# A change to a kernel

A Trainium2 kernel in Tile. Each change is traced through the code before it is run; then its result is given, and at the end why.

## The reference

~~~python
import numpy as np
def setup_inputs():
    batch, heads, seq, dim = 8, 12, 512, 64
    return {
        "Q": np.random.randn(batch, heads, seq, dim).astype(np.float32),
        "K": np.random.randn(batch, heads, seq, dim).astype(np.float32),
        "V": np.random.randn(batch, heads, seq, dim).astype(np.float32),
    }
def reference(Q: np.ndarray, K: np.ndarray, V: np.ndarray) -> np.ndarray:
    Q_feat = np.maximum(0, Q)
    K_feat = np.maximum(0, K)
    KV = np.einsum('bhkd,bhkv->bhdv', K_feat, V)
    K_sum = np.sum(K_feat, axis=2)
    numerator = np.einsum('bhqd,bhdv->bhqv', Q_feat, KV)
    denominator = np.einsum('bhqd,bhd->bhq', Q_feat, K_sum)
    return (numerator / (denominator[:, :, :, None] + 1e-10)).astype(np.float32)
import numpy as _np_drawn
_drawn = setup_inputs
def setup_inputs():
    _np_drawn.random.seed(103631162)
    return _drawn()
~~~

## The kernel

This version passes the check below.

~~~python
from concourse import mybir
import concourse.bass as bass
import concourse.tile as tile
def kernel_body(
    tc: tile.TileContext,
    Q: bass.AP,
    K: bass.AP,
    V: bass.AP,
    out: bass.AP,
):
    nc = tc.nc
    B, H, S, D = Q.shape
    assert D == 64
    P = 128
    D1, D4 = D + 1, D + 4
    R = S * 4 // P
    RQ = 2 * R
    U = RQ // 2
    NO = B * H // 8
    assert NO * 8 == B * H and R == 16
    RING = 6
    NOUT = 11
    RUNS = (1,) * 11
    fp32 = mybir.dt.float32
    bf16 = mybir.dt.bfloat16
    Act = mybir.ActivationFunctionType
    Alu = mybir.AluOpType
    PE, PL, VE, AC, SP = nc.tensor, nc.gpsimd, nc.vector, nc.scalar, nc.sync
    def view(X):
        return X.rearrange("b h s d -> (b h s d)").rearrange("(n p f) -> n p f", p=P, f=RQ * D)
    Qr, Kr, Vr, Or = view(Q), view(K), view(V), view(out)
    def sb(name, shape, dt):
        return nc.alloc_sbuf_tensor(name, shape, dt)[:]
    handles = []
    def sems(*names):
        new = [nc.alloc_semaphore(n) for n in names]
        handles.extend(new)
        return new
    ident = sb("ident", [P, P], bf16)
    ident32 = sb("ident32", [P, P], fp32)
    mask_k = sb("mask_k", [P, 2], fp32)
    mask_v = sb("mask_v", [P, 2], fp32)
    mask_h = sb("mask_h", [P, 8, 2], fp32)
    k_all = sb("k_all", [P, RING, RQ, D], bf16)
    v_all = sb("v_all", [P, RING, RQ, D], bf16)
    q_all = sb("q_all", [P, RING + 1, U * P], bf16)
    o_all = sb("o_all", [P, NOUT, RQ, D], fp32)
    o_sb = [o_all[:, i] for i in range(NOUT)]
    k8, v8 = o_sb[0], o_sb[1]
    q_sb = sb("q_sb", [P, U, P], bf16)
    qt_sb = sb("qt_sb", [P, U, P], bf16)
    kf = [sb(f"kf{i}", [P, R, 2, D], bf16) for i in range(2)]
    vo_all = sb("vo", [P, 2, R, 2, D4], bf16)
    vo = [vo_all[:, i] for i in range(2)]
    kvd = sb("kvd", [P, 8, 2 * D1], bf16)
    ot = sb("ot", [P, U, 8, 16], fp32)
    own = sb("own", [P, U, 8, 2], fp32)
    den = sb("den", [P, RQ], fp32)
    rec = [sb(f"rec{i}", [P, RQ], fp32) for i in range(2)]
    ps_kv = nc.alloc_psum_tensor("ps_kv", [P, 2, 512], fp32)[:]
    ps_q = [nc.alloc_psum_tensor(f"ps_q{i}", [P, 512], fp32)[:] for i in range(2)]
    ps_o = [nc.alloc_psum_tensor(f"ps_o{i}", [P, 1024], fp32)[:] for i in range(2)]
    ps_den = ps_q[1][:, 0:256].rearrange("p (u h c) -> p u h c", u=U, h=8)
    ALL, LAST = sems("all", "last")
    GONE, = sems("gone")
    ID, STG, PR0, PR1, DEN, NRM0, NRM1, DV = sems(
        "id", "stg", "pr0", "pr1", "den", "nrm0", "nrm1", "dv")
    VC, KVD, OT = sems("vc", "kvd", "ot")
    CQ0, CQ1, CK0, CK1, CB0, CB1, CD, CO0, CO1 = sems(
        "cq0", "cq1", "ck0", "ck1", "cb0", "cb1", "cd", "co0", "co1")
    landed = {}
    stored = sems("st0") * 2 + [ALL] * (NO - 4) + [LAST] * 2
    def land(name):
        landed[name], = sems(name)
        return landed[name]
    PE.addr_align(256, offset=0, max_nops=0)
    for eng, to, X, c in ((SP, k8, Kr, "k0"), (AC, v8, Vr, "v0")):
        d = eng.dma_start(out=to.rearrange("p r d -> p (r d)"), in_=X[0]).then_inc(land(c), 16)
        tc.no_tile_sem_insts.add(d.ins.name)
    tc.close()
    tc.compile()
    PL.addr_align(128, offset=112, max_nops=0)
    VE.addr_align(128, offset=120, max_nops=0)
    PL.dma_start(out=q_all[:, RING], in_=Qr[0], single_packet=True).then_inc(land("q0"), 16)
    run_of = {0: 0}
    def slot(o):
        return (o - 1) % RING if o > 0 else RING
    def load(o, n):
        last, to = o + n - 1 - RING, slot(o)
        for X, tile_, c, freed in ((Kr, k_all, "k", PR1), (Vr, v_all, "v", VC), (Qr, q_all, "q", None)):
            if last > 0 and freed:
                PL.wait_ge(freed, last + 1)
            t = tile_ if c == "q" else tile_.rearrange("p n r d -> p n (r d)")
            PL.dma_start(out=t[:, to:to + n], in_=X[o:o + n].rearrange("n p f -> p n f"),
                         single_packet=True).then_inc(land(f"{c}{o}"), 16)
        for i in range(o, o + n):
            run_of[i] = o
    def buf(o):
        return (o + 1) % NOUT
    def store(eng, o):
        eng.wait_ge(NRM1, o + 2)
        eng.dma_start(out=Or[o], in_=o_sb[buf(o)].rearrange("p r d -> p (r d)")).then_inc(stored[o], 16)
    def store_pair(o):
        PL.wait_ge(NRM1, o + 3)
        PL.dma_start(out=Or[o:o + 2].rearrange("n p f -> p n f"),
                     in_=o_all[:, buf(o):buf(o) + 2].rearrange("p n r d -> p n (r d)"),
                     single_packet=True).then_inc(stored[o], 16)
    PL.memset(ident, 0.0).then_inc(ID, 1)
    PL.wait_ge(ID, 1)
    PL.affine_select(out=ident, in_=ident, compare_op=Alu.not_equal, fill=1.0, base=0,
                     pattern=[[-1, P]], channel_multiplier=1).then_inc(ID, 1)
    o = 1
    for n in RUNS:
        load(o, n)
        o += n
    assert o == NO
    for i in range(0, NO - 2, 2):
        store_pair(i)
    PL.sem_inc(GONE, 1)
    for i in range(NO - 2, NO):
        store(SP, i)
    seen = set()
    def arrived(eng, c, o):
        s = landed[f"{c}{run_of[o]}"]
        if (eng.engine, s.num) not in seen:
            seen.add((eng.engine, s.num))
            eng.wait_ge(s, 16)
    def back(j):
        for v in range(8):
            t = PE.transpose(ps_o[j][:, P * v:P * v + P], ot[:, 8 * j + v].rearrange("p h c -> p (h c)"), ident32)
        t.then_inc((CB0, CB1)[j], 1)
    def into(i):
        PE.wait_ge(STG, i)
        for j in range(2):
            if j:
                PE.wait_ge(DEN, i)
            dst = ps_q[j].bitcast(bf16).rearrange("p (u f) -> p u f", u=U // 2)
            for u in range(U // 2):
                if j and u == U // 2 - 1:
                    PE.wait_ge(VC, i)
                t = PE.transpose(dst[:, u], q_sb[:, j * (U // 2) + u], ident)
            t.then_inc((CQ0, CQ1)[j], 1)
        for g in range(2):
            PE.wait_ge((PR0, PR1)[g], i)
            for r in range(R):
                for half in range(2):
                    rows = slice(64 * half, 64 * half + 64)
                    t = PE.matmul(ps_kv[:, half, 0:2 * (D + 2)].rearrange("p (t d) -> p t d", t=2),
                                  kf[g][rows, r].rearrange("p s d -> p (s d)"), vo[g][rows, r, :, 1:D4 - 1],
                                  start=(g == 0 and r == 0), stop=(g == 1 and r == R - 1), skip_group_check=True)
            t.then_inc((CK0, CK1)[g], 1)
    def turn(i):
        with PE.If(i < NO + 1):
            into(i)
        PE.wait_ge(OT, i)
        back(0)
        back(1)
        PE.wait_ge(KVD, i)
        for u in range(U):
            t = PE.matmul(ps_den[:, u], qt_sb[:, u], kvd[:, :, 0:2 * D1:2 * D1 - 1],
                          start=True, stop=True, skip_group_check=True)
        t.then_inc(CD, 1)
        q = qt_sb.rearrange("p u (h c) -> p u h c", h=8)
        for j in range(2):
            PE.wait_ge((NRM0, NRM1)[j], i)
            ps = ps_o[j].rearrange("p (h u c) -> p h u c", h=4, u=U)
            for h in range(4):
                t = PE.matmul(ps[:, h], kvd[:, 4 * j + h, 1:2 * D + 1], q[:, :, 4 * j + h, :],
                              start=True, stop=True, skip_group_check=True)
            t.then_inc((CO0, CO1)[j], 1)
    with PE.Fori(1, NO + 2) as i:
        turn(i)
    def v_rows(o, g):
        rows = slice(R * g, R * g + R)
        return v_all[:, slot(o), rows] if o > 0 else v8[:, rows]
    def k_rows(o, g):
        rows = slice(R * g, R * g + R)
        return k_all[:, slot(o), rows] if o > 0 else k8[:, rows]
    def v_scalar(o):
        arrived(AC, "v", o)
        if o == 0:
            AC.wait_ge(ID, 5)
        AC.activation(vo[0][:, :, 1, 2:D + 2], v_rows(o, 0), Act.Copy, scale=mask_v[:, 1:2]).then_inc(VC, 1)
    v_scalar(0)
    for o in range(NO):
        for j in range(2):
            AC.wait_ge((CQ0, CQ1)[j], o + 1)
            AC.activation(qt_sb[:, j * (U // 2):(j + 1) * (U // 2)],
                          ps_q[j].bitcast(bf16).rearrange("p (u f) -> p u f", u=U // 2), Act.Relu)
        AC.wait_ge(CK1, o + 1)
        for s in range(2):
            for c in range(2):
                t = AC.copy(
                    kvd[64 * c:64 * c + 64, s::2, c * D1:c * D1 + D1].rearrange("p (g t) d -> p g t d", t=2),
                    ps_kv[64 * s:64 * s + 64, :, 0:2 * (D + 2)].rearrange(
                        "p g (t d) -> p g t d", t=2)[:, :, :, c:c + D1])
        t.then_inc(KVD, 1)
        if o + 1 < NO:
            v_scalar(o + 1)
        for j in range(2):
            AC.wait_ge((CO0, CO1)[j], o + 1)
            t = AC.copy(ot[:, :, 4 * j:4 * j + 4],
                        ps_o[j].rearrange("p (h u c) -> p u h c", h=4, u=U))
        t.then_inc(OT, 1)
    AC.wait_ge(KVD, NO)
    AC.wait_ge(DEN, NO + 1)
    AC.sem_inc(KVD, 1)
    def prep(o, g):
        arrived(VE, "k", o)
        for s in range(2):
            VE.tensor_scalar(kf[g][:, :, s, :], k_rows(o, g), scalar1=0.0,
                             scalar2=mask_k[:, s:s + 1], op0=Alu.max, op1=Alu.mult)
        arrived(VE, "v", o)
        for t in range(1 + g):
            if t and o:
                VE.wait_ge(DV, 2 * o + DV0)
            x = VE.tensor_scalar(vo[g][:, :, t, 2:D + 2], v_rows(o, g), scalar1=mask_v[:, t:t + 1],
                                 scalar2=None, op0=Alu.mult)
        x.then_inc((PR0, PR1)[g], 1)
    def stage(o):
        arrived(VE, "q", o)
        VE.tensor_copy(q_sb.rearrange("p u f -> p (u f)"), q_all[:, slot(o)]).then_inc(STG, 1)
    def norm(o):
        dst = o_sb[buf(o)]
        if o >= NOUT:
            VE.wait_ge(stored[o - NOUT], 16)
        if o == NO - 1:
            VE.wait_ge(DV, 2 * o + 2 + DV0)
        if o == 0:
            VE.wait_ge(VC, 1)
        for j in range(2):
            rs = slice(R * j, R * j + R)
            VE.wait_ge((CB0, CB1)[j], o + 2)
            VE.tensor_tensor(dst[:, rs], ps_o[j].rearrange("p (r d) -> p r d", d=D),
                             rec[o % 2][:, rs].unsqueeze(2).to_broadcast([P, R, D]),
                             op=Alu.mult).then_inc((NRM0, NRM1)[j], 1)
    def denominators(o):
        VE.wait_ge(CD, o + 1)
        VE.scalar_tensor_tensor(
            own.rearrange("p u h c -> p u (h c)"), ps_den.rearrange("p u h c -> p u (h c)"), 1e-10,
            mask_h.rearrange("p h c -> p (h c)").unsqueeze(1).to_broadcast([P, U, 16]),
            op0=Alu.add, op1=Alu.mult).then_inc(DEN, 1)
        VE.wait_ge(DEN, o + 2)
        VE.tensor_reduce(out=den.rearrange("p (u c) -> p u c", c=2), in_=own.rearrange("p u h c -> p u c h"),
                         op=Alu.add, axis=mybir.AxisListType.X).then_inc(DV, 1)
        VE.wait_ge(DV, 2 * o + 1 + DV0)
        VE.reciprocal(rec[o % 2], den).then_inc(DV, 1)
    VE.memset(kvd.rearrange("p h d -> p (h d)").bitcast(fp32), 0.0).then_inc(DEN, 1)
    VE.memset(ot.rearrange("p u h c -> p (u h c)"), 0.0).then_inc(OT, 1)
    VE.wait_ge(ID, 2)
    VE.tensor_copy(ident32, ident).then_inc(ID, 1)
    VE.wait_ge(ID, 3)
    VE.tensor_reduce(out=mask_v, in_=ident32.rearrange("p (a t b) -> p t a b", a=2, t=2),
                     op=Alu.add, axis=mybir.AxisListType.XY).then_inc(ID, 1)
    VE.tensor_reduce(out=mask_k, in_=ident32.rearrange("p (t s b) -> p s t b", t=4, s=2),
                     op=Alu.add, axis=mybir.AxisListType.XY).then_inc(NRM0, 1)
    VE.tensor_reduce(out=mask_h, in_=ident32.rearrange("p (h b) -> p h b", h=8).unsqueeze(2).to_broadcast([P, 8, 2, 16]),
                     op=Alu.add, axis=mybir.AxisListType.X).then_inc(NRM1, 1)
    VE.wait_ge(ID, 4)
    VE.tensor_copy(vo_all.rearrange("p g r t d -> p (g r) t d")[:, :, :, 1:D4 - 1][:, :, :, 0:D + 2:D1],
                   mask_v.unsqueeze(1).unsqueeze(3).to_broadcast([P, 2 * R, 2, 2])).then_inc(ID, 1)
    DV0 = 0
    VE.wait_ge(ID, 5)
    prep(0, 0)
    prep(0, 1)
    stage(0)
    for o in range(NO):
        if o + 1 < NO:
            VE.wait_ge(CK0, o + 1)
            prep(o + 1, 0)
            stage(o + 1)
        if o > 0:
            norm(o - 1)
        denominators(o)
        if o + 1 < NO:
            prep(o + 1, 1)
    norm(NO - 1)
    SP.wait_ge(CO1, NO + 1)
    SP.wait_ge(GONE, 1)
    used = sorted(s.num for s in handles if s.num not in (ALL.num, LAST.num))
    assert used == list(range(used[0], used[-1] + 1))
    SP.sem_clear(range(used[0], used[-1] + 1))
    SP.wait_ge(ALL, 16 * (NO - 4) // 2)
    SP.wait_ge(LAST, 32)
    SP.sem_clear(range(ALL.num, LAST.num + 1))
_INS = ['Q', 'K', 'V']
_OUTS = [((8, 12, 512, 64), 'float32')]
def kernel(**inputs):
    import numpy as _np
    import concourse.bacc as _bacc
    import concourse.tile as _tile
    from concourse import mybir as _mybir
    from concourse.bass_utils import run_bass_kernel_spmd as _run
    nc = _bacc.Bacc("TRN2", target_bir_lowering=False, num_devices=1)
    arrays, args = {}, []
    for name in _INS:
        a = _np.ascontiguousarray(inputs[name])
        if a.dtype.kind in "iu":
            a = a.astype(_np.int64)
        arrays[f"in_{name}_dram"] = a
        args.append(nc.dram_tensor(f"in_{name}_dram", a.shape, _mybir.dt.from_np(a.dtype), kind="ExternalInput").ap())
    for i, (shape, dtype) in enumerate(_OUTS):
        dt = _mybir.dt.from_np(_np.dtype(dtype))
        args.append(nc.dram_tensor(f"out_{i}_dram", shape, dt, kind="ExternalOutput").ap())
    with _tile.TileContext(nc) as tc:
        kernel_body(tc, *args)
    r = _run(nc, [arrays], core_ids=[0])
    got = tuple(r.results[0][f"out_{i}_dram"] for i in range(len(_OUTS)))
    return got[0]
~~~

## The check

Each version is built for the chip and then run in the instruction-level simulator with its race detector on. The run must end, and the outputs must be finite and agree with the reference within bounds. A version can fail by a data race, a semaphore race, a deadlock, NaN or inf, wrong values, a read of memory that it has not written, or a refusal by the build. The simulator fills memory that was never written with NaN and refuses most reads of bytes that still belong to an earlier tile. Tile gives a tile its slot at its first write; tiles of one tag take their slots in the order in which the code first writes them, while other ready work may be reordered; a deadlock over slots is found when the kernel is built. The race detector takes semaphore waits and drains, with what follows from them, as order. Queue order serves between TensorE's matmuls and transposes, except in the row-tile case below; on another engine it does not order a compute instruction's write after an earlier compute instruction's read, whatever the distance. It also counts as data races, when nothing orders them, two engines on one PSUM bank and 32-partition quadrant, reads included; two matmuls from different row tiles of one tiling mode into one bank and quadrant; and two Pool instructions in which different Q7 cores both read or both write the same 16 partitions, the cores being counted from each operand's start partition. A wait on an engine's compute instruction covers its earlier compute instructions. Most reads of SBUF or PSUM bytes last written under another tensor's name are refused, padding included.

## Change 1, to the kernel above

~~~diff
--- before.py
+++ after.py
@@ -98,10 +98,10 @@
     def buf(o):
         return (o + 1) % NOUT
     def store(eng, o):
-        eng.wait_ge(NRM1, o + 2)
+        eng.wait_ge(NRM1, o + 3)
         eng.dma_start(out=Or[o], in_=o_sb[buf(o)].rearrange("p r d -> p (r d)")).then_inc(stored[o], 16)
     def store_pair(o):
-        PL.wait_ge(NRM1, o + 3)
+        PL.wait_ge(NRM1, o + 4)
         PL.dma_start(out=Or[o:o + 2].rearrange("n p f -> p n f"),
                      in_=o_all[:, buf(o):buf(o) + 2].rearrange("p n r d -> p n (r d)"),
                      single_packet=True).then_inc(stored[o], 16)
@@ -150,11 +150,6 @@
                                   start=(g == 0 and r == 0), stop=(g == 1 and r == R - 1), skip_group_check=True)
             t.then_inc((CK0, CK1)[g], 1)
     def turn(i):
-        with PE.If(i < NO + 1):
-            into(i)
-        PE.wait_ge(OT, i)
-        back(0)
-        back(1)
         PE.wait_ge(KVD, i)
         for u in range(U):
             t = PE.matmul(ps_den[:, u], qt_sb[:, u], kvd[:, :, 0:2 * D1:2 * D1 - 1],
@@ -168,6 +163,11 @@
                 t = PE.matmul(ps[:, h], kvd[:, 4 * j + h, 1:2 * D + 1], q[:, :, 4 * j + h, :],
                               start=True, stop=True, skip_group_check=True)
             t.then_inc((CO0, CO1)[j], 1)
+        with PE.If(i < NO + 1):
+            into(i)
+        PE.wait_ge(OT, i)
+        back(0)
+        back(1)
     with PE.Fori(1, NO + 2) as i:
         turn(i)
     def v_rows(o, g):
@@ -179,7 +179,7 @@
     def v_scalar(o):
         arrived(AC, "v", o)
         if o == 0:
-            AC.wait_ge(ID, 5)
+            AC.wait_ge(ID, 4)
         AC.activation(vo[0][:, :, 1, 2:D + 2], v_rows(o, 0), Act.Copy, scale=mask_v[:, 1:2]).then_inc(VC, 1)
     v_scalar(0)
     for o in range(NO):
@@ -198,13 +198,10 @@
         if o + 1 < NO:
             v_scalar(o + 1)
         for j in range(2):
-            AC.wait_ge((CO0, CO1)[j], o + 1)
+            AC.wait_ge((CO0, CO1)[j], o + 2)
             t = AC.copy(ot[:, :, 4 * j:4 * j + 4],
                         ps_o[j].rearrange("p (h u c) -> p u h c", h=4, u=U))
         t.then_inc(OT, 1)
-    AC.wait_ge(KVD, NO)
-    AC.wait_ge(DEN, NO + 1)
-    AC.sem_inc(KVD, 1)
     def prep(o, g):
         arrived(VE, "k", o)
         for s in range(2):
@@ -235,7 +232,7 @@
                              rec[o % 2][:, rs].unsqueeze(2).to_broadcast([P, R, D]),
                              op=Alu.mult).then_inc((NRM0, NRM1)[j], 1)
     def denominators(o):
-        VE.wait_ge(CD, o + 1)
+        VE.wait_ge(CD, o + 2)
         VE.scalar_tensor_tensor(
             own.rearrange("p u h c -> p u (h c)"), ps_den.rearrange("p u h c -> p u (h c)"), 1e-10,
             mask_h.rearrange("p h c -> p (h c)").unsqueeze(1).to_broadcast([P, U, 16]),
@@ -245,22 +242,22 @@
                          op=Alu.add, axis=mybir.AxisListType.X).then_inc(DV, 1)
         VE.wait_ge(DV, 2 * o + 1 + DV0)
         VE.reciprocal(rec[o % 2], den).then_inc(DV, 1)
-    VE.memset(kvd.rearrange("p h d -> p (h d)").bitcast(fp32), 0.0).then_inc(DEN, 1)
+    VE.memset(kvd.rearrange("p h d -> p (h d)").bitcast(fp32), 0.0).then_inc(KVD, 1)
     VE.memset(ot.rearrange("p u h c -> p (u h c)"), 0.0).then_inc(OT, 1)
     VE.wait_ge(ID, 2)
-    VE.tensor_copy(ident32, ident).then_inc(ID, 1)
-    VE.wait_ge(ID, 3)
+    VE.tensor_copy(ident32, ident).then_inc(DEN, 1)
+    VE.wait_ge(DEN, 1)
     VE.tensor_reduce(out=mask_v, in_=ident32.rearrange("p (a t b) -> p t a b", a=2, t=2),
                      op=Alu.add, axis=mybir.AxisListType.XY).then_inc(ID, 1)
     VE.tensor_reduce(out=mask_k, in_=ident32.rearrange("p (t s b) -> p s t b", t=4, s=2),
-                     op=Alu.add, axis=mybir.AxisListType.XY).then_inc(NRM0, 1)
+                     op=Alu.add, axis=mybir.AxisListType.XY).then_inc(NRM0, 2)
     VE.tensor_reduce(out=mask_h, in_=ident32.rearrange("p (h b) -> p h b", h=8).unsqueeze(2).to_broadcast([P, 8, 2, 16]),
-                     op=Alu.add, axis=mybir.AxisListType.X).then_inc(NRM1, 1)
-    VE.wait_ge(ID, 4)
+                     op=Alu.add, axis=mybir.AxisListType.X).then_inc(NRM1, 2)
+    VE.wait_ge(ID, 3)
     VE.tensor_copy(vo_all.rearrange("p g r t d -> p (g r) t d")[:, :, :, 1:D4 - 1][:, :, :, 0:D + 2:D1],
                    mask_v.unsqueeze(1).unsqueeze(3).to_broadcast([P, 2 * R, 2, 2])).then_inc(ID, 1)
     DV0 = 0
-    VE.wait_ge(ID, 5)
+    VE.wait_ge(ID, 4)
     prep(0, 0)
     prep(0, 1)
     stage(0)
@@ -275,7 +272,6 @@
         if o + 1 < NO:
             prep(o + 1, 1)
     norm(NO - 1)
-    SP.wait_ge(CO1, NO + 1)
     SP.wait_ge(GONE, 1)
     used = sorted(s.num for s in handles if s.num not in (ALL.num, LAST.num))
     assert used == list(range(used[0], used[-1] + 1))
~~~

### Trace

1. The hunks in order.
- `store` and `store_pair`: the NRM1 thresholds rise by one (`o + 3`, `o + 4`).
- `turn`: the KVD wait, the `ps_den` matmuls and the `ps_o` product matmuls now come before `into(i)` and `back`. This touches qt_sb, kvd, ot, ps_q[1], ps_o, CD, CO0 and CO1.
- `v_scalar`: the ID wait goes from 5 to 4.
- The AC loop: the CO waits become `o + 2`. The tail that waited on KVD and DEN and incremented KVD is gone.
- `denominators`: the CD wait becomes `o + 2`.
- Setup: the kvd memset increments KVD, the ident32 copy increments DEN, and mask_k and mask_h increment NRM0 and NRM1 by 2. The ID waits drop by one.
- SP: `SP.wait_ge(CO1, NO + 1)` is removed.

2. ID count. Pool gives 2. `VE.wait_ge(ID, 2)` is followed by the ident32 copy, which now counts on DEN (1), and `VE.wait_ge(DEN, 1)` orders the reductions that read it. mask_v takes ID to 3, `VE.wait_ge(ID, 3)` follows, and the vo column copy takes it to 4. `AC.wait_ge(ID, 4)` and `VE.wait_ge(ID, 4)` are both met. mask_k and mask_h are earlier Vector instructions, covered by the wait on the later copy. This closes.

3. PE's first trip, i = 1, NO = 12. `PE.wait_ge(KVD, i)` needs 1, which the kvd memset supplies. Next comes `PE.matmul(ps_den[:, u], qt_sb[:, u], kvd[...])`. kvd holds zeros. Who has written qt_sb? Its only writer is `AC.activation(qt_sb[:, ...], ps_q[j]..., Act.Relu)`, behind `AC.wait_ge((CQ0, CQ1)[j], o + 1)`. With o = 0 that needs CQ0 = 1, and CQ0 is incremented only at the end of the transposes in `into(1)`. PE now reaches `into(1)` after these matmuls.

4. Could another instruction fill qt_sb first? The setup memsets cover ident, kvd and ot only, and q_sb is a different tensor. So the eight matmuls at i = 1 read a [128, 8, 128] bf16 operand that nobody has written, on every schedule. The product matmuls then wait on NRM0 >= 1 and NRM1 >= 1 (both reach 2 in setup) and read qt_sb again through `q[:, :, 4 * j + h, :]`. In the old order `into(1)` and KVD = 1 from AC's copies came first, so both halves of qt_sb had been written.

5. Does the bad result reach the output? The simulator's fill is NaN, and NaN times a zero of kvd is still NaN, so ps_den and ps_o hold NaN after trip 1. `denominators(0)` waits for CD >= 2 and AC waits for CO0 >= 2, so neither reads those values. `into(1)` and `back` overwrite ps_q[1] and ps_o by transposes, and trip 2 rewrites the results with start=True. The outputs would escape the NaN. The reads of unwritten memory remain, and the check rejects such reads in themselves.

6. Trip 2. KVD is 2 after AC's o = 0 copies (1 from memset + 1). The den matmuls bring CD to 2, which meets `VE.wait_ge(CD, o + 2)` at o = 0. NRM0 >= 2 is met by setup. CO0 and CO1 reach 2 and AC at o = 0 copies ot, so OT = 2. Meanwhile `into(2)` waits for DEN >= 2 from `denominators(0)`, then `back` waits for OT >= 2 and gives CB = 2, which `norm(0)` wants. NRM goes to 3 and trip 3's wait of 3 is met. No cycle appears.

7. Middle trip, i = 7. KVD 7 comes from o = 5. NRM0 >= 7 comes from `norm(4)` (2 + 5), whose CB0 >= 6 was given in trip 6. CD 7 releases `denominators(5)`, which gives DEN = 7 for `into(7)`. Consistent.

8. Last trip, i = 13. KVD = 1 + 12 = 13 without the removed tail increment. NRM0 >= 13 is `norm(10)`: 2 + 11. CD = 13 and CO = 13 meet `o + 2` at o = 11. The `If` skips `into`, OT = 13 allows `back`, and CB = 13 meets `norm(11)`. No deadlock.

9. Reuse of the shared buffers. Is a write into ps_q[1] by `into(i)` ordered after Vector's read of ps_den there? `PE.wait_ge(DEN, i)` counts `denominators(i - 2)`, the group multiplied in trip i; closed. ps_q[0] and ps_kv reads by AC for group o end before KVD = o + 2, which trip o + 2 waits for ahead of `into`. AC rewrites qt_sb after CQ0, later on PE than the matmuls that read it; likewise kvd after CK1. `prep(o + 1, 1)` rewrites kf[1] after CD >= o + 2, which follows `into(o + 1)` on PE. All closed.

10. KVD now has two incrementing engines. AC's first increment follows CK1 >= 1, which PE gives after its own wait KVD >= 1, so the increments are ordered and no wait can be met by either.

11. Stores. `norm(o)` takes NRM1 to o + 3, matching `store`; a pair needs o + 4. SP's last store waits for NRM1 >= 14, after `norm(11)`, hence after CB1 = 13, PE's last increment, and after OT and CO1. The removed CO1 wait is therefore implied before the clear.

12. The increments of 2 on Vector instructions: the Trainium skill's overview states that compute semaphores increment by 1, while DMA ones go by 16. Whether the builder refuses 2 is not shown in the printed lines. It is a small build-time risk.

13. Weighing. Counts, bank use and the clear all close. The certain fault on every schedule is trip 1 reading qt_sb before its only writer can run. It is met at PE's first matmuls, before any output exists. It could be reported as the NaN seen on the way, but the cause is the unwritten operand. The forecast is a read of never-written memory, with a NaN report as the nearest alternative.

Verdict before the run: it reads memory that it has not written, or goes out of bounds (chance of passing: 8 in 100).

### Result

The version read memory that it had not written, or went out of bounds.

~~~text
RuntimeError: Attempt to read data for sbuf tensor qt_sb (id: 16) accessed memory that's uninitialized
~~~

## Trying a fix

Steps 3 and 4 found this fault: the message's qt_sb is the operand read by PE's trip-1 matmuls. Zeros must reach it before KVD becomes 1; a Vector memset ahead of the kvd memset does so and keeps the new trip order.

~~~diff
--- before.py
+++ after.py
@@ -243,4 +243,5 @@
         VE.wait_ge(DV, 2 * o + 1 + DV0)
         VE.reciprocal(rec[o % 2], den).then_inc(DV, 1)
+    VE.memset(qt_sb.rearrange("p u f -> p (u f)"), 0.0)
     VE.memset(kvd.rearrange("p h d -> p (h d)").bitcast(fp32), 0.0).then_inc(KVD, 1)
     VE.memset(ot.rearrange("p u h c -> p (u h c)"), 0.0).then_inc(OT, 1)
~~~

PE's wait for KVD >= 1 covers both memsets, so trip 1 multiplies zeros by zeros. AC first rewrites qt_sb after CQ0 >= 1, which PE gives later than that wait, so the two writers are ordered. No semaphore count changes and no tensor is added. The remaining risk is a second fault in the reordered loop that the early stop hid; the counts through trip 13 and the final clear appear to close. Chance of passing: 88 in 100.

The patched version passed the check.

The run confirms that the memset removes the reported read and that the reordered loop passes; it was not run on a chip. By the code the outputs are the same with and without the memset, since trip 1's products are discarded either way: the patch only satisfies the check's rule on unwritten memory. Nothing of the change is given up, and no wait is added. The cause's "Zeros must reach it before KVD becomes 1" is too strict: trip 1's products are never read, so any write of finite values to all of qt_sb that PE waits for ahead of trip 1's first matmul would serve.

## Why change 1 failed

The deciding rule is the check's: the operands of a matmul must be written before it reads them, even where the result is discarded. In the passing kernel `into` came first, and KVD = 1 came from AC's copies, which follow both activations.

By the code only the checker objects. Vector and AC wait for CD, CO0 and CO1 at 2, and later writes overwrite ps_den and ps_o. The failing version was not run on a chip.

The trace in hindsight. The forecast was right, for the right cause; steps 3 and 4 decided it. Step 4 is false in "the eight matmuls at i = 1 read a [128, 8, 128] bf16 operand": R = 512 * 4 / 128 = 16, RQ = 32 and U = 16, so sixteen matmuls read [128, 16, 128]. The cause is unaffected. Step 5 is loose in "ps_den and ps_o hold NaN after trip 1": `into(1)` and `back` run later in that same trip and overwrite both, so any NaN would stand there only until those transposes.

The semaphore counts recount correctly. The pass of the patched version settles, in the simulator only, the doubts of steps 6 to 11 on deadlock, reuse, shared KVD and the clear. It also settles step 12's build doubt: `then_inc(NRM0, 2)` stays in that version and is accepted, although the Trainium skill's overview says compute semaphores increment by 1. That run does not show what a chip does with it.

To carry over. When a loop is rotated so that a consumer runs before its producer on the first trip, list every operand of that first consumer and find a write that is ordered before it, by a wait or otherwise. Here kvd and ot had been seeded, and qt_sb had not.
